# A change to a kernel

A Trainium2 kernel in raw Bass. Each change is traced through the code before it is run; then its result is given, and at the end why.

## The inputs

From the reference program:

~~~python
D_MODEL = 1024
BATCH = 1
SEQ = 2048
DEPTH = 2
CHUNK = 64
N_A_LAYERS = DEPTH // 2
N_B_LAYERS = DEPTH - N_A_LAYERS
RET_HEADS = 4
RET_QK_DIM = D_MODEL // RET_HEADS
RET_V_DIM = 2 * RET_QK_DIM
RET_WIDTH = RET_HEADS * RET_V_DIM
SWA_HEADS = 16
SWA_KV_HEADS = 2
SWA_GROUP = SWA_HEADS // SWA_KV_HEADS
SWA_HEAD_DIM = 64
SWA_WIDTH = SWA_HEADS * SWA_HEAD_DIM
WINDOW = 128
WINDOW_CHUNKS = WINDOW // CHUNK
ROPE_THETA = 10000.0
EPS = 1e-6
NEG_INF = -1e30
kernel_name = "yoco_retention_swa_sink_hybrid"
_drawn_inputs = setup_inputs
def setup_inputs(seed: int = 0) -> dict:
    key = jax.random.key(seed)
    ks = jax.random.split(key, 12)
    f32 = jnp.float32
    x = jax.random.normal(ks[0], (BATCH, SEQ, D_MODEL), f32)
    ret_norm = 1.0 + 0.02 * jax.random.normal(ks[1], (N_A_LAYERS, D_MODEL), f32)
    ret_w_in = jax.random.normal(ks[2], (N_A_LAYERS, D_MODEL, 2 * D_MODEL + 2 * RET_WIDTH), f32) * D_MODEL ** -0.5
    ret_w_out = jax.random.normal(ks[3], (N_A_LAYERS, RET_WIDTH, D_MODEL), f32) * RET_WIDTH ** -0.5
    kv_norm = 1.0 + 0.02 * jax.random.normal(ks[4], (D_MODEL,), f32)
    w_kv = jax.random.normal(ks[5], (D_MODEL, 2 * SWA_KV_HEADS * SWA_HEAD_DIM), f32) * D_MODEL ** -0.5
    swa_norm = 1.0 + 0.02 * jax.random.normal(ks[6], (N_B_LAYERS, D_MODEL), f32)
    swa_w_in = jax.random.normal(ks[7], (N_B_LAYERS, D_MODEL, 2 * SWA_WIDTH), f32) * D_MODEL ** -0.5
    swa_sinks = 2.0 + jax.random.normal(ks[8], (N_B_LAYERS, SWA_HEADS), f32)
    swa_w_out = jax.random.normal(ks[9], (N_B_LAYERS, SWA_WIDTH, D_MODEL), f32) * SWA_WIDTH ** -0.5
    final_norm = 1.0 + 0.02 * jax.random.normal(ks[10], (D_MODEL,), f32)
    return {"x": x, "ret_norm": ret_norm, "ret_w_in": ret_w_in, "ret_w_out": ret_w_out,
            "kv_norm": kv_norm, "w_kv": w_kv, "swa_norm": swa_norm, "swa_w_in": swa_w_in,
            "swa_sinks": swa_sinks, "swa_w_out": swa_w_out, "final_norm": final_norm}
def setup_inputs(seed=0):
    import zlib
    import numpy as np
    out = dict(_drawn_inputs(seed))
    spreads = {}
    factors = {'kv_norm': 8.0, 'swa_norm': 8.0, 'swa_sinks': 8.0, 'final_norm': 2.923}
    for name, (base, spread) in spreads.items():
        noise = np.random.default_rng([zlib.crc32(name.encode()), seed]).standard_normal(out[name].shape)
        drawn = base * np.exp(spread * noise) if base else spread * noise
        out[name] = __import__('jax').numpy.asarray(drawn.astype(out[name].dtype))
    for name, factor in factors.items():
        out[name] = (out[name] * factor).astype(out[name].dtype)
    return out
~~~

## The kernel

This version passes the check below. Parts that the changes do not touch are left out, as marked.

~~~python
from contextlib import ExitStack
import numpy as np
import concourse.bass as bass
from concourse import mybir
F32 = mybir.dt.float32
F32R = mybir.dt.float32r
I32 = mybir.dt.int32
ALU = mybir.AluOpType
ACT = mybir.ActivationFunctionType
AX_X = mybir.AxisListType.X
P = 128
SEQ, D = 2048, 1024
BT = 512
BLOCKS = SEQ // BT
TT = BT // P
KT = D // P
HEADS, DK, DV = 4, 256, 512
RC = 256
SH, SKV, SD = 16, 2, 64
# ... lines 20 to 26 stand in the diff
POST_CHUNKS = 14
KV, Q0, Q1, O0 = 0, 1, 5, 10
GATE_CHUNK = [3, 3, 4, 4, 7, 7, 8, 9]
HALF_CHUNKS = (8, 9)
# ... lines 31 to 33 left out
    def __init__(self, sem, head=0, post=0, unit=1, credit=0):
        self.sem, self.head, self.post = sem, head, post
        self.unit, self.credit = unit, credit
        self.total = HEADS * head + post
class Place:
    def __init__(self, section, b=0, h=None):
        self.section, self.b, self.h = section, b, h
    def __call__(self, c, n):
        if self.section == "start":
            return n * c.unit
        base = c.credit + n
        if self.section == "post":
            base += HEADS * c.head
        assert base > 0
        value = self.b * (c.total * c.unit) + base * c.unit
        if self.section == "head" and c.head:
            value = value + self.h * (c.head * c.unit)
        return value
def build(nc, x, x_t, stream, rope_a, rope_b, mask, ident, ret_cols, gains, sinks, fnorm, out):
    with ExitStack() as ctx:
        def sb(name, shape, dt=F32):
            return ctx.enter_context(nc.sbuf_tensor(name, shape, dt))
        def count(name, **kw):
            return Count(ctx.enter_context(nc.semaphore(name)), **kw)
        ps = ctx.enter_context(nc.psum_tensor("ps", [P, 8, 512], F32))
# ... lines 59 to 63 left out
        hres = sb("hres", [P, TT, D])
        xhi = sb("xhi", [P, KT, BT], F32R)
        xlo = sb("xlo", [P, KT, BT], F32R)
        state = sb("state", [P, HEADS * 2 * DV])
        kwin = sb("kwin", [P, SKV, 10, CH])
        vwin = sb("vwin", [P, 2, 2, TT, P], F32R)
        idt = sb("idt", [P, P])
        ones = sb("ones", [P, P])
        cosa = sb("cosa", [P, 2, BT])
        cosb = sb("cosb", [P, 2, TT * 32])
        tri = sb("tri", [P, 2 * RC])
        rcol = sb("rcol", [P, HEADS * 16])
# ... lines 76 to 89 stand in the diff
        ov2 = sb("ov2", [P, 4])
        ors = sb("ors", [P, 4])
# ... lines 92 to 107 left out
        vhl = [fr[:, 6144 + i * 2048:6144 + (i + 1) * 2048].rearrange("p (t e) -> p t e", t=TT) for i in range(2)]
# ... lines 109 to 112 left out
        ff = sb("ff", [P, 10240])
        rot = ff[:, 0:1024].rearrange("p (d t) -> p d t", d=2)
        sinp = ff[:, 1024:2048].rearrange("p (d t) -> p d t", d=2)
        on = ff[:, 0:2048].rearrange("p (t e) -> p t e", t=TT)
        sg = ff[:, 2048:4096].rearrange("p (t e) -> p t e", t=TT)
# ... lines 118 to 122 left out
        rrow = cosa[:, 0, :]
        rdiag = ff[:, 8704:9216].rearrange("p (t k) -> p t k", t=TT)
        qrot = ff[:, 9216:9728]
        qsin = ff[:, 9728:10240]
# ... lines 127 to 138 stand in the diff
        w_stored = [count(f"w_stored{i}", head=4, post=7, unit=16) for i in range(2)]
        w_used = count("w_used", head=8, post=14, credit=2)
        ropes_loaded = count("ropes_loaded", post=2, unit=16, credit=2)
        x_loaded = count("x_loaded", post=1, unit=16, credit=1)
# ... lines 143 to 161 stand in the diff
        rrow_mm = count("inverse_rms_row", post=1)
# ... lines 163 to 170 left out
        v_hi = count("v_hi", head=4)
        v_lo = count("v_lo", head=4)
# ... lines 173 to 189 left out
        o_rstd = count("o_rstd", head=1)
# ... lines 191 to 194 left out
        g_silu = count("g_silu", head=4)
# ... lines 196 to 214 left out
        q2_tr = count("q_transposed", post=8)
        q2_out = count("q_stored", post=8)
        g2_mm = count("gate_tile", post=3)
        g2_scaled = count("gate_scaled", post=8)
        g2_silu = count("gate_silu", post=8)
        qk = count("qk", post=16)
# ... lines 221 to 238 left out
        h2_add = count("h_added_window", post=8, credit=5)
# ... lines 240 to 246 stand in the diff
            return [w[c % 2].rearrange("p (k n) -> p k n", k=kt) for w in (whi, wlo)]
        def chunk_gain(n):
            c = n - HEADS * HEAD_CHUNKS
            if c < 0 or c >= O0:
                return None
            if c == KV:
                return 1, 0, KT, CHUNK
            if c in (Q0, Q0 + 1, Q1, Q1 + 1):
                return 2, 4 * ((c - Q0) % 2), 4, CHUNK
# ... lines 256 to 264 stand in the diff
                post = n - HEADS * HEAD_CHUNKS
                row = n - (post > HALF_CHUNKS[0])
                first = CHUNK // 2 if post == HALF_CHUNKS[1] else 0
                return stream[row * P:(row + 1) * P, first:first + width(n)]
            def store_chunk(n):
# ... lines 270 to 280 stand in the diff
            for i in range(2):
                sp.wait_ge(w_stored[i].sem, 16 * (BLOCK_CHUNKS // 2))
            def load_split(at, c, src, width):
                sp.wait_ge(w_used.sem, at(w_used, c - 1))
                sp.dma_start(whl[c % 2][:, :, 0:width].bitcast(F32), src).then_inc(w_ready[c % 2].sem, 16)
            with sp.Fori(1, BLOCKS) as b:
# ... lines 287 to 291 left out
                for c in range(POST_CHUNKS):
                    n = HEADS * HEAD_CHUNKS + c
                    load_split(at, c, split_w[n * P:(n + 1) * P, :, 0:width(n)], width(n))
        @block.gpsimd
        def _(pool):
# ... lines 297 to 313 stand in the diff
                if n >= 2:
                    pool.wait_ge(w_stored[n % 2].sem, 16 * (n // 2))
                if chunk_gain(n) is None:
                    ins = pool.tensor_scalar(whi[n % 2], raw[n % 2][:, :], 1.0, 1.0, ALU.mult, ALU.mult)
                else:
                    norm, first_kt, kts, width = chunk_gain(n)
                    hi, src = [v[:, 0:width].rearrange("p (k n) -> p k n", k=kts) for v in (whi[n % 2], raw[n % 2])]
                    for k in range(kts):
# ... lines 322 to 344 stand in the diff
                pe.matmul(dst, lhs[0], rhs[0], start=start, stop=False)
                pe.matmul(dst, lhs[0], rhs[1], start=False, stop=False)
                return pe.matmul(dst, lhs[1], rhs[0], start=False, stop=stop)
            def over_tokens(t, bank, c, width, xs, first_kt, kts, start, stop):
                w = chunk_view(c, kts)
                for k in range(kts):
                    tok = slice(t * P, (t + 1) * P)
                    mm = three(ps[:, bank, 0:width], [v[:, first_kt + k, tok] for v in xs],
                               [v[:, k, 0:width] for v in w], start and k == 0, stop and k == kts - 1)
                return mm
# ... lines 355 to 390 stand in the diff
                            pe.wait_ge(rope_mul.sem, at(rope_mul, t + 2))
                        mm = over_tokens(t, t, 2, DV, xs, 0, 4, True, False)
                    mm.then_inc(w_used.sem, 1)
                    pe.wait_ge(rope_rot.sem, at(rope_rot, 4))
                    pe.wait_ge(h_add.sem, at(h_add, 0))
                    pe.wait_ge(h2_add.sem, at(h2_add, 0))
# ... lines 397 to 469 left out
                    for n in range(2):
                        w_wait(at, 7 + n - 1)
                        w = chunk_view(6 + n, 4)
                        for t in range(TT):
                            pe.wait_ge(yt_lo.sem, at(yt_lo, t + 1))
                            for e in range(4):
                                mm = three(ps[:, 4 * n + t, :], [v[:, e, t * P:(t + 1) * P] for v in ythl],
                                           [v[:, e, :] for v in w], e == 0, e == 3)
# ... lines 478 to 483 stand in the diff
                    if k == 4:
# ... lines 485 to 632 left out
                for n in range(2):
# ... lines 634 to 653 stand in the diff
                act.dma_start(xt[:, 4 * i:4 * i + 4, :],
                              x_t[bass.ds(blk * P, P), i * 4 * BT:(i + 1) * 4 * BT].rearrange("p (k t) -> p k t", k=4)
                              ).then_inc(xt_loaded[i].sem, 16)
            def load_ropes(blk):
                act.dma_start(cosa[:, :, :], rope_a[bass.ds(blk * P, P), :].rearrange("p (a t) -> p a t", a=2)).then_inc(ropes_loaded.sem, 16)
# ... lines 659 to 689 stand in the diff
                    act.wait_ge(rope_rot.sem, at(rope_rot, 2))
                    act.activation(qhl[0], rot, ACT.Copy).then_inc(q_hi.sem, 1)
                    act.wait_ge(rope_rot.sem, at(rope_rot, 4))
                    act.activation(khl[0], krot, ACT.Copy).then_inc(k_hi.sem, 1)
                    act.wait_ge(a_new.sem, at(a_new, 0))
                    act.sem_inc(passed, 1)
                    act.activation(rhl[0].rearrange("p d e -> p (d e)"), st, ACT.Copy, scale=col(12)).then_inc(r_hi.sem, 1)
                    act.wait_ge(kt_mm.sem, at(kt_mm, 1))
                    act.activation(kthl[0].rearrange("p t d -> p (t d)"), ps[:, 6:8, :].rearrange("p a c -> p (a c)"),
                                   ACT.Copy).then_inc(kt_hi.sem, 1)
                    act.wait_ge(s_mm.sem, at(s_mm, 2))
# ... lines 701 to 717 stand in the diff
                                       ACT.Copy).then_inc(yt_hi.sem, 1)
# ... lines 719 to 722 left out
                    for t in range(TT):
                        if t < 3:
# ... lines 725 to 731 stand in the diff
                if first:
# ... lines 733 to 746 stand in the diff
                for t in range(TT):
                    act.activation(vwin[:, 0, 1, t, :], ps[:, t, P:2 * P], ACT.Copy, scale=rstd[:, t:t + 1]).then_inc(v2_hi.sem, 1)
# ... lines 749 to 772 left out
                for s in range(18):
# ... lines 774 to 784 left out
                    if s >= 1 and s < 17:
# ... lines 786 to 788 left out
                        act.activation(pthl[0][:, (s - 1) % 2, :], ps[:, 6, :], ACT.Copy).then_inc(pt_hi.sem, 1)
# ... lines 790 to 792 left out
                    if s in (10, 11):
                        if s == 10:
                            act.wait_ge(y2.sem, at(y2, 16))
# ... lines 796 to 872 stand in the diff
                if chunk_gain(n) is None:
                    ins = dve.tensor_tensor(wlo[n % 2], raw[n % 2][:, :], whi[n % 2].bitcast(F32), ALU.subtract)
                else:
                    norm, first_kt, kts, width = chunk_gain(n)
                    lo, hi, src = [v[:, 0:width].rearrange("p (k n) -> p k n", k=kts) for v in (wlo[n % 2], whi[n % 2], raw[n % 2])]
                    for k in range(kts):
# ... lines 879 to 901 stand in the diff
                    r_flat = [r.rearrange("p d e -> p (d e)") for r in rhl]
                    def rope(n, dst):
                        both = [P, 2, BT]
                        dve.tensor_tensor(rot, ps[:, 2 * n:2 * n + 2, :], cosa[:, 0:1, :].broadcast_to(both), ALU.mult).then_inc(rope_mul.sem, 1)
                        dve.tensor_tensor(sinp, ps[:, 2 * n:2 * n + 2, :], cosa[:, 1:2, :].broadcast_to(both), ALU.mult).then_inc(rope_mul.sem, 1)
# ... lines 907 to 913 stand in the diff
                    dve.wait_ge(q_hi.sem, at(q_hi, 1))
                    less_hi(qhl[1], rot, qhl[0], q_lo)
                    if first:
# ... lines 917 to 924 left out
# ... lines 925 to 930 stand in the diff
                    for c in range(2):
                        dve.wait_ge(s_mm.sem, at(s_mm, c + 1))
                        dve.tensor_tensor(smask[:, c, :], ps[:, 4 + c, :], tri[:, :], ALU.mult).then_inc(s_masked.sem, 1)
# ... lines 934 to 938 left out
                    if first:
# ... lines 940 to 946 stand in the diff
                        dve.scalar_tensor_tensor(st, st, col(12), ps[:, 2 * c:2 * c + 2, :].rearrange("p d e -> p (d e)"),
                                                 ALU.mult, ALU.add).then_inc(a_new.sem, times)
# ... lines 949 to 982 left out
                    def add_to_h(n, t):
# ... lines 984 to 987 left out
                        cols = hres[:, t, n * 512:(n + 1) * 512]
# ... lines 989 to 994 stand in the diff
# ... lines 995 to 1010 left out
                if first:
# ... lines 1012 to 1018 stand in the diff
                dve.tensor_copy(vwin[SD:P, :, 0, 0, :], vwin[SD:P, :, 1, 3, :].bitcast(F32)).then_inc(v_carry.sem, 1)
                for k in range(KT):
                    dve.wait_ge(x_hi.sem, at(x_hi, k + 1))
# ... lines 1022 to 1028 stand in the diff
                spread(rstd, rdiag_done)
# ... lines 1030 to 1158 left out
                for f in range(4, 8):
                    dve.tensor_tensor(sgt[:, f, :], held[:, f - 4, :], sgt[:, f, :], ALU.mult).then_inc(y2_gated.sem, 1)
                for f in range(4, 8):
                    split_y(f)
# ... lines 1163 to 1169 stand in the diff
                    else:
# ... lines 1171 to 1197 stand in the diff
            one_block(BLOCKS - 1, False, True)
# ... lines 1199 to 1209 left out
    mask = (k * P + j <= i).astype(np.float32).reshape(P, 2 * RC)
    cols = np.zeros((P, HEADS, 16))
# ... lines 1212 to 1228 left out
        for base in (2 * D, 2 * D + HEADS * DV):
# ... lines 1230 to 1242 left out
    gains = np.stack([v.reshape(KT, P).T for v in (inputs["ret_norm"][0], inputs["kv_norm"], inputs["swa_norm"][0])], axis=1)
    s = inputs["swa_sinks"][0].reshape(SKV, 2, 2, 2).transpose(3, 1, 2, 0).reshape(2, 1, 8)
    sinks = np.broadcast_to(s, (2, CH, 8)).reshape(P, 2, 4)
# ... lines 1246 to 1262 left out
~~~

## The check

Each version is built for the chip and then run in the instruction-level simulator with its race detector on. The run must end, and the outputs must be finite and agree with the reference within bounds. A version can fail by a data race, a semaphore race, a deadlock, NaN or inf, wrong values, a read of memory that it has not written, or a refusal by the build. The simulator fills memory that was never written with NaN and refuses most reads of bytes that still belong to an earlier tile.

## Change 1, to the kernel above

~~~diff
--- before.py
+++ after.py
@@ -20,7 +20,7 @@
 CH = 64
 NCH = BT // CH
 EPS = 1e-6
-RSQRT_STEPS = 15
+X_ORDER = (4, 5, 6, 7, 0, 1, 2, 3)
 NEG = -1e30
 CHUNK = 2048
 HEAD_CHUNKS = 8
@@ -76,14 +76,15 @@
         gain = sb("gain", [P, 3, KT])
         sink = sb("sink", [P, 2, 4])
         nprev = sb("nprev", [P, 1])
-        mhalf = sb("mhalf", [P, 4])
+        mhalf = sb("mhalf", [P, 16])
         ssq = sb("ssq", [P, 4])
         rstd = sb("rstd", [P, 4])
         ms = sb("ms", [P, 4])
-        nwa = sb("nwa", [P, 4])
-        xms = sb("xms", [P, 4])
+        xssq = sb("xssq", [P, 16])
+        xms = sb("xms", [P, 16])
+        xall = sb("xall", [P, 16])
         xrstd = sb("xrstd", [P, 4])
-        nwb = sb("nwb", [P, 4])
+        vcol = sb("vcol", [P, HEADS, 4])
         bst = sb("bst", [P, TT, 6])
         mv = sb("mv", [P, TT, 2])
         ov = sb("ov", [P, 4])
@@ -127,12 +128,12 @@
         fn = ff[:, 9216:10240]
         xt = ff[:, 0:4096].rearrange("p (k t) -> p k t", k=KT)
         held = ff[:, 0:2048].rearrange("p (f t) -> p f t", f=4)
-        sqacc = ff[:, 8192:8704]
-        xrow = sqacc
-        sqtmp = ff[:, 9216:10240].rearrange("p (a t) -> p a t", a=2)
-        squares = ff[:, 0:4096].rearrange("p (t d) -> p t d", t=TT)
+        squares = ff[:, 4096:8192].rearrange("p (t d) -> p t d", t=TT)
+        xtok = ff[:, 6144:10240].rearrange("p (t d) -> p t d", t=TT)
         consts = count("consts_loaded")
         inits = count("memory_initialised")
+        mhalf_set = count("exponent_set")
+        gain_loaded = count("gains_loaded")
         w_loaded = [count(f"w_loaded{i}", head=4, post=7, unit=16) for i in range(2)]
         w_hi = count("w_hi", head=8, post=14)
         w_ready = [count(f"w_ready{i}", head=4, post=7, unit=16) for i in range(2)]
@@ -143,19 +144,20 @@
         out_stored = count("out_stored", post=4, unit=16, credit=1)
         fn_loaded = count("fn_loaded", post=1, unit=16)
         xt_loaded = [count(f"xt_loaded{i}", post=1, unit=16, credit=1) for i in range(2)]
-        sq_done = count("x_squares", post=8, credit=8)
-        sq_added = count("x_squares_added", post=7, credit=7)
-        ss_mm = count("x_square_sums", post=1, credit=1)
-        xms_done = count("x_mean_squares", post=1, credit=1)
-        xrstd_done = count("x_inverse_rms", post=1, credit=1)
+        xsq_sum = count("x_square_sums", post=1)
+        xtok_loaded = count("x_rows_loaded", post=1, unit=16)
+        xms_done = count("x_mean_squares", post=1)
+        xrstd_done = count("x_inverse_rms", post=1)
         xdiag_done = count("x_inverse_rms_spread", post=1, credit=1)
         xrow_mm = count("x_inverse_rms_row", post=1, credit=1)
-        xrow_done = count("x_inverse_rms_row_stored", post=1, credit=1)
-        xn_done = count("x_normed", post=8, credit=8)
+        ropes_scaled = count("ropes_scaled", post=1, credit=1)
+        vcol_step = count("x_inverse_rms_chosen", post=1, credit=1)
+        vcol_done = count("v_scales", post=1, credit=1)
         x_hi = count("x_hi", post=16, credit=8)
         x_lo = count("x_lo", post=16, credit=8)
         sq_sum = count("sq_sum", post=8)
-        rsqrt_step = count("rsqrt_step", post=2 * RSQRT_STEPS)
+        ms_done = count("mean_squares", post=2)
+        rstd_done = count("inverse_rms", post=2)
         ht_done = count("h_transposed", post=8)
         cosb_scaled = count("cosb_scaled", post=1)
         rdiag_done = count("inverse_rms_spread", post=1)
@@ -240,7 +242,7 @@
         fin = count("final_normed", post=4)
         nprev_set = count("nprev_set", post=1, credit=1)
         credited = [w_used, out_stored, a_new, o_mm, h_add, h2_add, nprev_set]
-        INITS, CONSTS = 7, 5
+        INITS, CONSTS = 6, 4
         passed = ctx.enter_context(nc.semaphore("waits_passed"))
         block = ctx.enter_context(nc.Block())
         def chunk_view(c, kt):
@@ -256,9 +258,7 @@
             return 2, 0, KT, CHUNK // 2 if c in HALF_CHUNKS else CHUNK
         @block.sync
         def _(sp):
-            for dst, src in ((idt[:, :], ident), (tri[:, :], mask), (rcol[:, :], ret_cols),
-                             (gain[:, :, :], gains), (sink[:, :, :], sinks)):
-                sp.dma_start(dst, src).then_inc(consts.sem, 16)
+            sp.dma_start(gain[:, :, :], gains).then_inc(gain_loaded.sem, 16)
             def width(n):
                 return CHUNK // 2 if n - HEADS * HEAD_CHUNKS in HALF_CHUNKS else CHUNK
             def raw_source(n):
@@ -270,11 +270,13 @@
                 sp.wait_ge(w_ready[n % 2].sem, 16 * (n // 2 + 1))
                 sp.dma_start(split_w[n * P:(n + 1) * P, :, 0:width(n)],
                              whl[n % 2][:, :, 0:width(n)].bitcast(F32)).then_inc(w_stored[n % 2].sem, 16)
-            sp.wait_ge(inits.sem, 1)
             for n in range(BLOCK_CHUNKS):
                 if n >= 2:
                     sp.wait_ge(w_ready[n % 2].sem, 16 * (n // 2))
                 sp.dma_start(raw[n % 2][:, 0:width(n)], raw_source(n)).then_inc(w_loaded[n % 2].sem, 16)
+                if n == 0:
+                    for dst, src in ((idt[:, :], ident), (rcol[:, :], ret_cols), (tri[:, :], mask), (sink[:, :, :], sinks)):
+                        sp.dma_start(dst, src).then_inc(consts.sem, 16)
                 if n >= 1:
                     store_chunk(n - 1)
             store_chunk(BLOCK_CHUNKS - 1)
@@ -297,17 +299,18 @@
             for n, c in enumerate(credited):
                 pool.memset(junk[:, n:n + 1], 0.0).then_inc(c.sem, c.credit * c.unit)
             pool.memset(junk[:, len(credited):len(credited) + 1], 0.0).then_inc(inits.sem, 1)
-            pool.memset(mhalf[:, :], -0.5).then_inc(inits.sem, 1)
+            pool.memset(mhalf[:, :], -0.5).then_inc(mhalf_set.sem, 1)
             pool.memset(ones[:, :], 1.0).then_inc(inits.sem, 1)
             pool.memset(nprev[:, :], NEG).then_inc(inits.sem, 1)
-            pool.memset(state[:, :], 0.0).then_inc(inits.sem, 1)
-            pool.memset(kwin[:, :, :, :], 0.0).then_inc(inits.sem, 1)
-            pool.memset(vwin[:, :, :, :, :].bitcast(F32), 0.0).then_inc(inits.sem, 1)
-            pool.wait_ge(inits.sem, INITS)
-            pool.wait_ge(consts.sem, 16 * CONSTS)
-            def x_root(at):
-                pool.wait_ge(xms_done.sem, at(xms_done, 1))
-                pool.tensor_tensor(xrstd[:, :], xms[:, :], mhalf[:, :], ALU.pow).then_inc(xrstd_done.sem, 1)
+            pool.wait_ge(mhalf_set.sem, 1)
+            pool.wait_ge(gain_loaded.sem, 16)
+            def x_root(n):
+                cols = slice(4, 16) if n else slice(0, 4)
+                pool.wait_ge(xms_done.sem, n + 1)
+                pool.tensor_tensor(xall[:, cols], xms[:, cols], mhalf[:, cols], ALU.pow).then_inc(xrstd_done.sem, 1)
+            def h_root(at, n):
+                pool.wait_ge(ms_done.sem, at(ms_done, n))
+                pool.tensor_tensor(rstd[:, :], ms[:, :], mhalf[:, 0:4], ALU.pow).then_inc(rstd_done.sem, 1)
             def round_chunk(n):
                 pool.wait_ge(w_loaded[n % 2].sem, 16 * (n // 2 + 1))
                 pool.wait_ge(w_used.sem, n + 1)
@@ -322,23 +325,37 @@
                         ins = pool.tensor_scalar(hi[:, k, :], src[:, k, :], gain[:, norm, first_kt + k:first_kt + k + 1], 1.0, ALU.mult, ALU.mult)
                 ins.then_inc(w_hi.sem, 1)
             round_chunk(0)
-            x_root(Place("start"))
+            pool.memset(vwin[:, :, :, :, :].bitcast(F32), 0.0).then_inc(inits.sem, 1)
             def o_root(at):
                 pool.wait_ge(o_var.sem, at(o_var, 1))
-                pool.tensor_tensor(ors[:, :], ov2[:, :], mhalf[:, :], ALU.pow).then_inc(o_rstd.sem, 1)
+                pool.tensor_tensor(ors[:, :], ov2[:, :], mhalf[:, 0:4], ALU.pow).then_inc(o_rstd.sem, 1)
             for h in range(HEADS):
                 for c in range(HEAD_CHUNKS):
                     if h > 0 or c > 0:
                         round_chunk(h * HEAD_CHUNKS + c)
+                    if h == 0 and c == 1:
+                        x_root(0)
+                    if h == 3 and c == 6:
+                        x_root(1)
                     if c == 5:
                         o_root(Place("head", 0, h))
             for c in range(POST_CHUNKS):
                 round_chunk(HEADS * HEAD_CHUNKS + c)
-            x_root(Place("post", 0))
-            with pool.Fori(1, BLOCKS) as b:
+                if c == Q0:
+                    h_root(Place("post", 0), 1)
+            h_root(Place("post", 0), 2)
+            with pool.Fori(1, BLOCKS - 1) as b:
                 with pool.Fori(0, HEADS) as h:
                     o_root(Place("head", b, h))
-                x_root(Place("post", b))
+                h_root(Place("post", b), 1)
+                h_root(Place("post", b), 2)
+            with pool.Fori(0, HEADS) as h:
+                o_root(Place("head", BLOCKS - 1, h))
+            at = Place("post", BLOCKS - 1)
+            h_root(at, 1)
+            for t in range(TT):
+                pool.wait_ge(ms_done.sem, at(ms_done, 2 + t))
+                pool.tensor_tensor(rstd[:, t:t + 1], ms[:, t:t + 1], mhalf[:, 0:1], ALU.pow).then_inc(rstd_done.sem, 1)
         @block.tensor
         def _(pe):
             def three(dst, lhs, rhs, start, stop):
@@ -355,36 +372,32 @@
             xs = [xhi, xlo]
             def w_wait(at, c):
                 pe.wait_ge(w_ready[c % 2].sem, at(w_ready[c % 2], c // 2 + 1))
-            def next_square_sums(at):
-                pe.wait_ge(sq_added.sem, at(sq_added, 7))
-                for t in range(TT):
-                    mm = pe.matmul(ps[:, 0, t:t + 1], sqacc[:, t * P:(t + 1) * P], ones[:, 0:1], start=True, stop=True)
-                mm.then_inc(ss_mm.sem, 1)
-            def next_rms_row(at):
+            def next_rms_row(at, bank):
                 pe.wait_ge(xdiag_done.sem, at(xdiag_done, 1))
                 for t in range(TT):
-                    mm = pe.matmul(ps[:, 0, t * P:(t + 1) * P], rdiag[:, t, :], idt[:, :], start=True, stop=True)
+                    mm = pe.matmul(ps[:, bank, t * P:(t + 1) * P], rdiag[:, t, :], idt[:, :], start=True, stop=True)
                 mm.then_inc(xrow_mm.sem, 1)
-            pe.wait_ge(consts.sem, 16 * CONSTS)
-            pe.wait_ge(inits.sem, INITS)
-            next_square_sums(Place("start"))
-            next_rms_row(Place("start"))
             def one_block(b, first, last):
-                with pe.Fori(0, HEADS) as h:
+                def one_head(h, begin=False):
                     at = Place("head", b, h)
                     pe.wait_ge(h_add.sem, at(h_add, -4))
                     pe.wait_ge(h2_add.sem, at(h2_add, -4))
-                    pe.wait_ge(xrow_done.sem, at(xrow_done, 0))
+                    if not begin:
+                        pe.wait_ge(ropes_scaled.sem, at(ropes_scaled, 0))
                     for c in (0, 1):
                         w_wait(at, c)
                         w = chunk_view(c, KT)
-                        for k in range(KT):
+                        for n, k in enumerate(X_ORDER):
                             if c == 0:
-                                pe.wait_ge(x_lo.sem, at(x_lo, k + 1 - KT))
+                                pe.wait_ge(x_lo.sem, at(x_lo, n + 1 - KT))
                             for f in range(2):
                                 mm = three(ps[:, 2 * c + f, :], [v[:, k, f * P:(f + 1) * P] for v in w],
-                                           [v[:, k, :] for v in xs], k == 0, k == KT - 1)
+                                           [v[:, k, :] for v in xs], n == 0, n == KT - 1)
                         mm.then_inc(w_used.sem, 1)
+                        if begin and c == 0:
+                            pe.wait_ge(consts.sem, 16 * CONSTS)
+                            pe.wait_ge(inits.sem, INITS)
+                            next_rms_row(Place("start"), 4)
                     w_wait(at, 3 - 1)
                     for t in range(TT):
                         if t % 2 == 0:
@@ -478,6 +491,10 @@
                             mm.then_inc(out_mm.sem if t < 3 else w_used.sem, 1)
                             if n == 0 and t == 0:
                                 transpose_y(3)
+                if first:
+                    one_head(0, True)
+                with pe.Fori(1 if first else 0, HEADS) as h:
+                    one_head(h)
                 at = Place("post", b)
                 pe.wait_ge(h_add.sem, at(h_add, -4))
                 for k in range(KT):
@@ -634,20 +651,18 @@
                     w_wait(at, O0 + 3 + n - 1)
                     for t in range(TT):
                         window_out(n, 1, t)
-                        if n == 0 and t == 1:
+                        if n == 0 and t == 3 and not last:
                             pe.wait_ge(h2_add.sem, at(h2_add, 1))
-                            next_square_sums(at)
-                        if n == 0 and t == 3:
-                            next_rms_row(at)
+                            next_rms_row(at, 0)
             one_block(0, True, False)
             with pe.Fori(1, BLOCKS - 1) as b:
                 one_block(b, False, False)
             one_block(BLOCKS - 1, False, True)
         @block.scalar
         def _(act):
-            def square_sums(at, first):
+            def square_sums(at, final):
                 for t in range(TT):
-                    if first == 4:
+                    if final:
                         act.wait_ge(h2_add.sem, at(h2_add, 5 + t))
                     act.activation(squares[:, t, :], hres[:, t, :], ACT.Square, accum_out=ssq[:, t:t + 1]).then_inc(sq_sum.sem, 1)
             def load_xt(i, blk):
@@ -659,31 +674,39 @@
                 act.dma_start(cosb[:, :, :], rope_b[bass.ds(blk * P, P), :].rearrange("p (a t) -> p a t", a=2)).then_inc(ropes_loaded.sem, 16)
             def load_x(blk):
                 act.dma_start(hres[:, :, :], x[bass.ds(blk * BT, BT), :].rearrange("(t p) d -> p t d", p=P)).then_inc(x_loaded.sem, 16)
-            def next_squares(at):
-                for n in range(KT):
-                    k = (n + 4) % KT
-                    if k % 4 == 0:
-                        act.wait_ge(xt_loaded[k // 4].sem, at(xt_loaded[k // 4], 1))
-                    if n >= 3:
-                        act.wait_ge(sq_added.sem, at(sq_added, n - 2))
-                    dst = sqacc if n == 0 else sqtmp[:, n % 2, :]
-                    act.activation(dst, xt[:, k, :], ACT.Square).then_inc(sq_done.sem, 1)
-            def next_hi(at):
-                for k in range(KT):
-                    act.wait_ge(xn_done.sem, at(xn_done, k + 1))
+            def next_hi(at, half):
+                act.wait_ge(xt_loaded[half].sem, at(xt_loaded[half], 1))
+                for k in range(4 * half, 4 * half + 4):
                     act.activation(xhi[:, k, :], xt[:, k, :], ACT.Copy, scale=gain[:, 0, k:k + 1]).then_inc(x_hi.sem, 1)
+            def load_rows(blk):
+                act.dma_start(xtok, x[blk * BT:(blk + 1) * BT, :].rearrange("(t p) d -> p t d", p=P)).then_inc(xtok_loaded.sem, 16)
+            def row_squares(blk):
+                act.wait_ge(xtok_loaded.sem, 16 * blk)
+                for t in range(TT):
+                    ins = act.activation(xtok[:, t, :], xtok[:, t, :], ACT.Square, accum_out=xssq[:, 4 * blk + t:4 * blk + t + 1])
+                ins.then_inc(xsq_sum.sem, 1)
             load_xt(1, 0)
             load_xt(0, 0)
-            next_squares(Place("start"))
+            load_x(0)
             load_ropes(0)
-            load_x(0)
+            act.wait_ge(gain_loaded.sem, 16)
+            next_hi(Place("start"), 1)
+            next_hi(Place("start"), 0)
+            act.wait_ge(x_loaded.sem, 16)
+            for t in range(TT):
+                ins = act.activation(squares[:, t, :], hres[:, t, :], ACT.Square, accum_out=xssq[:, t:t + 1])
+            ins.then_inc(xsq_sum.sem, 1)
+            act.wait_ge(xsq_sum.sem, 1)
+            load_rows(1)
             act.wait_ge(consts.sem, 16 * CONSTS)
             act.wait_ge(inits.sem, INITS)
-            next_hi(Place("start"))
+            def store_out(blk):
+                for t in range(TT):
+                    act.wait_ge(fin.sem, Place("post", blk)(fin, t + 1))
+                    act.dma_start(out[bass.ds(blk * BT + t * P, P), :], hres[:, t, :]).then_inc(out_stored.sem, 16)
             def one_block(b, first, last):
-                def one_head(h):
+                def one_head(h, seam=False):
                     at = Place("head", b, h)
-                    n0 = h * HEAD_CHUNKS if first else None
                     col = lambda n: rcol[:, bass.ds(h * 16 + n, 1)]
                     st = state[:, bass.ds(h * (2 * DV), 2 * DV)]
                     act.wait_ge(o_mm.sem, at(o_mm, 0))
@@ -701,17 +724,28 @@
                     for c in range(2):
                         act.wait_ge(s_masked.sem, at(s_masked, c + 1))
                         act.activation(shl[0][:, c].rearrange("p k q -> p (k q)"), smask[:, c, :], ACT.Copy).then_inc(s_hi.sem, 1)
+                    if seam:
+                        store_out(b - 1)
+                    act.wait_ge(vcol_done.sem, at(vcol_done, 0))
                     for t in range(TT):
                         if t < 3:
                             act.wait_ge(v_mm.sem, at(v_mm, t + 1))
                         else:
                             act.wait_ge(w_used.sem, at(w_used, 4))
                         act.sem_inc(passed, 1)
-                        act.activation(vhl[0][:, t, :], ps[:, t, :], ACT.Copy, scale=col(t)).then_inc(v_hi.sem, 1)
+                        act.activation(vhl[0][:, t, :], ps[:, t, :], ACT.Copy, scale=vcol[:, h, t:t + 1]).then_inc(v_hi.sem, 1)
                     act.wait_ge(a_new.sem, at(a_new, 1))
                     act.wait_ge(o_cross.sem, at(o_cross, 1))
                     act.sem_inc(passed, 1)
                     act.activation(rhl[0].rearrange("p d e -> p (d e)"), st, ACT.Copy, scale=col(12)).then_inc(r_hi.sem, 1)
+                    if seam:
+                        act.wait_ge(out_stored.sem, Place("post", b - 1)(out_stored, 4))
+                        load_x(b)
+                    if first and h < BLOCKS - 1:
+                        row_squares(h + 1)
+                        if h + 2 < BLOCKS:
+                            act.wait_ge(xsq_sum.sem, h + 2)
+                            load_rows(h + 2)
                     def yt_to_hi(t):
                         act.wait_ge(yt_mm.sem, at(yt_mm, t + 1))
                         act.activation(ythl[0][:, :, t * P:(t + 1) * P], ps[:, 4 + t, :].rearrange("p (e c) -> p e c", e=4),
@@ -725,7 +759,7 @@
                             act.wait_ge(g_mm.sem, at(g_mm, t + 1))
                         else:
                             act.wait_ge(w_used.sem, at(w_used, 6))
-                        act.activation(sg[:, t, :], ps[:, t, :], ACT.Silu).then_inc(g_silu.sem, 1)
+                        act.activation(sg[:, t, :], ps[:, t, :], ACT.Silu, scale=xrstd[:, t:t + 1]).then_inc(g_silu.sem, 1)
                         if t >= 1:
                             yt_to_hi(t - 1)
                     yt_to_hi(3)
@@ -733,14 +767,14 @@
                     for h in range(HEADS):
                         one_head(h)
                 else:
-                    with act.Fori(0, HEADS) as h:
+                    one_head(0, True)
+                    with act.Fori(1, HEADS) as h:
                         one_head(h)
-                n0 = HEADS * HEAD_CHUNKS
                 at = Place("post", b)
                 for k in range(KT):
                     act.wait_ge(ht_done.sem, at(ht_done, k + 1))
                     act.activation(xhi[:, k, :], ps[:, k, :], ACT.Copy).then_inc(x_hi.sem, 1)
-                square_sums(at, 0)
+                square_sums(at, False)
                 act.activation(kwin[:, :, 5, :], kwin[:, :, 9, :], ACT.Copy).then_inc(k_carry.sem, 1)
                 act.wait_ge(k_parts.sem, at(k_parts, 2))
                 act.wait_ge(v_carry.sem, at(v_carry, 1))
@@ -796,77 +830,54 @@
                         split_y(2 * (s - 10))
                         split_y(2 * (s - 10) + 1)
                     if s == 16:
-                        act.wait_ge(qk.sem, at(qk, 16))
-                        load_xt(1, b + 1)
-                        act.wait_ge(g2_scaled.sem, at(g2_scaled, 8))
-                        load_ropes(b + 1)
+                        if not last:
+                            act.wait_ge(qk.sem, at(qk, 16))
+                            load_xt(1, b + 1)
+                            act.wait_ge(g2_scaled.sem, at(g2_scaled, 8))
+                            load_ropes(b + 1)
+                        act.wait_ge(q2_tr.sem, at(q2_tr, 8))
+                        act.dma_start(fn[:, :], fnorm.partition_broadcast(P)).then_inc(fn_loaded.sem, 16)
                 for f in range(4, 8):
                     act.wait_ge(y2_gated.sem, at(y2_gated, f - 3))
                     split_y(f)
-                load_xt(0, b + 1)
-                next_squares(at)
                 if not last:
-                    next_hi(at)
-                act.wait_ge(sq_added.sem, at(sq_added, 7))
-                act.dma_start(fn[:, :], fnorm.partition_broadcast(P)).then_inc(fn_loaded.sem, 16)
-                square_sums(at, 4)
-                for t in range(TT):
-                    act.wait_ge(fin.sem, at(fin, t + 1))
-                    act.dma_start(out[bass.ds(b * BT + t * P, P), :], hres[:, t, :]).then_inc(out_stored.sem, 16)
-                if not last:
-                    act.wait_ge(out_stored.sem, at(out_stored, 4))
-                    load_x(b + 1)
+                    load_xt(0, b + 1)
+                    next_hi(at, 1)
+                    next_hi(at, 0)
+                square_sums(at, True)
+                if last:
+                    store_out(b)
             one_block(0, True, False)
             with act.Fori(1, BLOCKS - 1) as b:
                 one_block(b, False, False)
             one_block(BLOCKS - 1, False, True)
             act.wait_ge(out_stored.sem, 16 * (1 + 4 * BLOCKS))
-            act.wait_ge(ropes_loaded.sem, 16 * (2 + 2 * BLOCKS))
         @block.vector
         def _(dve):
             def less_hi(dst, src, hi, c):
                 return dve.tensor_tensor(dst, src, hi.bitcast(F32), ALU.subtract).then_inc(c.sem, 1)
             def scaled_less_hi(dst, src, scale, hi, c):
                 return dve.scalar_tensor_tensor(dst, src, scale, hi.bitcast(F32), ALU.mult, ALU.subtract).then_inc(c.sem, 1)
-            def inverse_root(at, n, squares):
-                base = n * RSQRT_STEPS
-                def step(i, ins):
-                    ins.then_inc(rsqrt_step.sem, 1)
-                    dve.wait_ge(rsqrt_step.sem, at(rsqrt_step, base + i))
+            def mean_square(at, n, squares):
                 dve.wait_ge(sq_sum.sem, at(sq_sum, squares))
-                step(1, dve.tensor_scalar(ms[:, :], ssq[:, :], 1.0 / D, EPS, ALU.mult, ALU.add))
-                step(2, dve.tensor_scalar(nwa[:, :].bitcast(I32), ms[:, :].bitcast(I32), 1, None, ALU.logical_shift_right))
-                step(3, dve.tensor_scalar(nwb[:, :].bitcast(I32), nwa[:, :].bitcast(I32), -1.0, float(0x5F3759DF), ALU.mult, ALU.add))
-                for i in range(3):
-                    src, dst = nwb, rstd if i == 2 else nwb
-                    step(4 * i + 4, dve.tensor_tensor(nwa[:, :], src[:, :], src[:, :], ALU.mult))
-                    step(4 * i + 5, dve.tensor_tensor(nwa[:, :], nwa[:, :], ms[:, :], ALU.mult))
-                    step(4 * i + 6, dve.tensor_scalar(nwa[:, :], nwa[:, :], -0.5, 1.5, ALU.mult, ALU.add))
-                    step(4 * i + 7, dve.tensor_tensor(dst[:, :], src[:, :], nwa[:, :], ALU.mult))
-            def add_next_squares(at):
-                for k in range(1, KT):
-                    dve.wait_ge(sq_done.sem, at(sq_done, k + 1))
-                    if k > 1:
-                        dve.wait_ge(sq_added.sem, at(sq_added, k - 1))
-                    dve.tensor_tensor(sqacc, sqacc, sqtmp[:, k % 2, :], ALU.add).then_inc(sq_added.sem, 1)
-            def next_mean_square(at):
-                dve.wait_ge(ss_mm.sem, at(ss_mm, 1))
-                dve.tensor_scalar(xms[:, :], ps[:, 0, 0:4], 1.0 / D, EPS, ALU.mult, ALU.add).then_inc(xms_done.sem, 1)
+                dve.tensor_scalar(ms[:, :], ssq[:, :], 1.0 / D, EPS, ALU.mult, ALU.add).then_inc(ms_done.sem, 1)
             def spread(root, c):
                 dve.tensor_tensor(rdiag, ones[:, :].unsqueeze(1).broadcast_to([P, TT, P]),
                                   root[:, :].unsqueeze(2).broadcast_to([P, TT, P]), ALU.mult).then_inc(c.sem, 1)
-            def spread_next_root(at):
-                dve.wait_ge(xrstd_done.sem, at(xrstd_done, 1))
+            def next_root(at, blk):
+                dve.tensor_copy(xrstd[:, :], xall[:, bass.ds(blk * 4, 4)]).then_inc(vcol_step.sem, 1)
+                dve.wait_ge(vcol_step.sem, at(vcol_step, 1))
+                dve.tensor_tensor(vcol[:, :, :], rcol[:, :].rearrange("p (h c) -> p h c", h=HEADS)[:, :, 0:4],
+                                  xrstd[:, :].unsqueeze(1).broadcast_to([P, HEADS, 4]), ALU.mult).then_inc(vcol_done.sem, 1)
                 spread(xrstd, xdiag_done)
-            def next_norm(at, k):
-                if k == 0:
-                    dve.wait_ge(xrow_mm.sem, at(xrow_mm, 1))
-                    dve.tensor_copy(xrow, ps[:, 0, :]).then_inc(xrow_done.sem, 1)
-                    dve.wait_ge(xrow_done.sem, at(xrow_done, 1))
-                dve.tensor_tensor(xt[:, k, :], xt[:, k, :], xrow, ALU.mult).then_inc(xn_done.sem, 1)
-            def next_lo(at, first, k):
-                dve.wait_ge(x_hi.sem, at(x_hi, first + k + 1))
-                dve.wait_ge(xn_done.sem, at(xn_done, k + 1))
+            def scale_ropes(at, bank):
+                dve.wait_ge(ropes_loaded.sem, at(ropes_loaded, 2))
+                dve.wait_ge(xrow_mm.sem, at(xrow_mm, 1))
+                dve.tensor_tensor(cosa[:, :, :], cosa[:, :, :], ps[:, bank:bank + 1, :].broadcast_to([P, 2, BT]),
+                                  ALU.mult).then_inc(ropes_scaled.sem, 1)
+            def next_lo(at, first, n):
+                k = X_ORDER[n]
+                dve.wait_ge(x_hi.sem, at(x_hi, first + n + 1))
                 scaled_less_hi(xlo[:, k, :], xt[:, k, :], gain[:, 0, k:k + 1], xhi[:, k, :], x_lo)
             def split_chunk(n):
                 dve.wait_ge(w_hi.sem, n + 1)
@@ -879,23 +890,33 @@
                         ins = dve.scalar_tensor_tensor(lo[:, k, :], src[:, k, :], gain[:, norm, first_kt + k:first_kt + k + 1],
                                                        hi[:, k, :].bitcast(F32), ALU.mult, ALU.subtract)
                 ins.then_inc(w_ready[n % 2].sem, 16)
+            dve.memset(state[:, :], 0.0).then_inc(inits.sem, 1)
+            dve.memset(kwin[:, :, :, :], 0.0).then_inc(inits.sem, 1)
             at = Place("start")
-            add_next_squares(at)
+            split_chunk(0)
+            for n in range(KT):
+                next_lo(at, 0, n)
+            dve.wait_ge(xsq_sum.sem, 1)
+            dve.tensor_scalar(xms[:, 0:4], xssq[:, 0:4], 1.0 / D, EPS, ALU.mult, ALU.add).then_inc(xms_done.sem, 1)
+            split_chunk(1)
             dve.wait_ge(consts.sem, 16 * CONSTS)
             dve.wait_ge(inits.sem, INITS)
-            split_chunk(0)
-            next_mean_square(at)
-            spread_next_root(at)
-            next_norm(at, 0)
-            for k in range(KT):
-                if k + 1 < KT:
-                    next_norm(at, k + 1)
-                next_lo(at, 0, k)
+            dve.wait_ge(xrstd_done.sem, 1)
+            next_root(at, 0)
+            scale_ropes(at, 4)
+            def norm_tile(blk, t, roots):
+                dve.wait_ge(rstd_done.sem, Place("post", blk)(rstd_done, roots))
+                dve.scalar_tensor_tensor(hres[:, t, :], hres[:, t, :], rstd[:, t:t + 1], fn[:, :],
+                                         ALU.mult, ALU.mult).then_inc(fin.sem, 1)
+            def final_norm(blk):
+                dve.wait_ge(fn_loaded.sem, Place("post", blk)(fn_loaded, 1))
+                for t in range(TT):
+                    norm_tile(blk, t, 2)
             def one_block(b, first, last):
-                def one_head(h):
+                def one_head(h, seam=False):
                     at = Place("head", b, h)
                     n0 = h * HEAD_CHUNKS if first else None
-                    if first:
+                    if first and h > 0:
                         split_chunk(n0 + 1)
                     col = lambda n, m=1: rcol[:, bass.ds(h * 16 + n, m)]
                     st = state[:, bass.ds(h * (2 * DV), 2 * DV)]
@@ -907,7 +928,7 @@
                         dve.wait_ge(rope_mul.sem, at(rope_mul, 2 * n + 2))
                         dve.tensor_tensor(dst[:, 0, :], rot[:, 0, :], sinp[:, 1, :], ALU.subtract).then_inc(rope_rot.sem, 1)
                         dve.tensor_tensor(dst[:, 1, :], rot[:, 1, :], sinp[:, 0, :], ALU.add).then_inc(rope_rot.sem, 1)
-                    dve.wait_ge(ropes_loaded.sem, at(ropes_loaded, 0))
+                    dve.wait_ge(ropes_scaled.sem, at(ropes_scaled, 0))
                     dve.wait_ge(w_used.sem, at(w_used, 1))
                     rope(0, rot)
                     dve.wait_ge(rope_rot.sem, at(rope_rot, 2))
@@ -925,6 +946,8 @@
                     scaled_less_hi(r_flat[1], st, col(12), r_flat[0], r_lo)
                     if first:
                         split_chunk(n0 + 3)
+                    if seam:
+                        final_norm(b - 1)
                     dve.wait_ge(kt_hi.sem, at(kt_hi, 1))
                     less_hi(kthl[1].rearrange("p t d -> p (t d)"), ps[:, 6:8, :].rearrange("p a c -> p (a c)"),
                             kthl[0].rearrange("p t d -> p (t d)"), kt_lo)
@@ -940,7 +963,7 @@
                         split_chunk(n0 + 4)
                     for t in range(TT):
                         dve.wait_ge(v_hi.sem, at(v_hi, t + 1))
-                        scaled_less_hi(vhl[1][:, t, :], ps[:, t, :], col(t), vhl[0][:, t, :], v_lo)
+                        scaled_less_hi(vhl[1][:, t, :], ps[:, t, :], vcol[:, h, t:t + 1], vhl[0][:, t, :], v_lo)
                     def state_update(c, times=1):
                         dve.wait_ge(u_mm.sem, at(u_mm, c + 1))
                         dve.wait_ge(r_lo.sem, at(r_lo, c + 1))
@@ -989,6 +1012,9 @@
                         dve.tensor_tensor(cols, cols, ps[:, 4 * n + t, :], ALU.add).then_inc(h_add.sem, 1)
                     if first:
                         split_chunk(n0 + 6)
+                    if first and h == 3:
+                        dve.wait_ge(xsq_sum.sem, 4)
+                        dve.tensor_scalar(xms[:, 4:16], xssq[:, 4:16], 1.0 / D, EPS, ALU.mult, ALU.add).then_inc(xms_done.sem, 1)
                     dve.wait_ge(x_loaded.sem, at(x_loaded, 0))
                     gate_y(0)
                     gate_y(1)
@@ -1012,7 +1038,8 @@
                     for h in range(HEADS):
                         one_head(h)
                 else:
-                    with dve.Fori(0, HEADS) as h:
+                    one_head(0, True)
+                    with dve.Fori(1, HEADS) as h:
                         one_head(h)
                 n0 = HEADS * HEAD_CHUNKS
                 at = Place("post", b)
@@ -1022,7 +1049,8 @@
                     less_hi(xlo[:, k, :], ps[:, k, :], xhi[:, k, :], x_lo)
                 if first:
                     split_chunk(n0 + Q0)
-                inverse_root(at, 0, 4)
+                mean_square(at, 1, 4)
+                dve.wait_ge(rstd_done.sem, at(rstd_done, 1))
                 tab = cosb[:, :, :].rearrange("p a (t c) -> p a t c", t=TT)
                 dve.tensor_tensor(tab, tab, rstd[:, :].unsqueeze(1).unsqueeze(3).broadcast_to([P, 2, TT, 32]),
                                   ALU.mult).then_inc(cosb_scaled.sem, 1)
@@ -1163,7 +1191,12 @@
                 if first:
                     split_chunk(n0 + O0 + 2)
                     split_chunk(n0 + O0 + 3)
-                add_next_squares(at)
+                if not last:
+                    if first:
+                        dve.wait_ge(xrstd_done.sem, 2)
+                    next_root(at, b + 1)
+                    for n in range(4):
+                        next_lo(at, 8, n)
                 def add_to_h2(n, t):
                     if t < 3:
                         dve.wait_ge(o2_mm.sem, at(o2_mm, 3 * n + t + 1))
@@ -1171,27 +1204,32 @@
                         dve.wait_ge(w_used.sem, at(w_used, O0 + 3 + n))
                     cols = hres[:, t, n * 512:(n + 1) * 512]
                     dve.tensor_tensor(cols, cols, ps[:, 4 * n + t, :], ALU.add).then_inc(h2_add.sem, 1)
-                add_to_h2(0, 0)
-                add_to_h2(0, 1)
-                next_mean_square(at)
-                spread_next_root(at)
-                add_to_h2(0, 2)
-                add_to_h2(0, 3)
+                for t in range(TT):
+                    add_to_h2(0, t)
+                    if not last:
+                        next_lo(at, 8, 4 + t)
                 if not last:
-                    next_norm(at, 0)
-                for k in range(KT):
-                    if not last:
-                        if k + 1 < KT:
-                            next_norm(at, k + 1)
-                        next_lo(at, 8, k)
-                    if k % 2 == 1:
-                        add_to_h2(1, k // 2)
-                inverse_root(at, 1, 8)
-                dve.wait_ge(h2_add.sem, at(h2_add, 8))
-                dve.wait_ge(fn_loaded.sem, at(fn_loaded, 1))
-                for t in range(TT):
-                    dve.scalar_tensor_tensor(hres[:, t, :], hres[:, t, :], rstd[:, t:t + 1], fn[:, :],
-                                             ALU.mult, ALU.mult).then_inc(fin.sem, 1)
+                    scale_ropes(at, 0)
+                    for t in range(TT):
+                        add_to_h2(1, t)
+                    mean_square(at, 2, 8)
+                else:
+                    def mean_square_of(t):
+                        dve.wait_ge(sq_sum.sem, at(sq_sum, 5 + t))
+                        dve.tensor_scalar(ms[:, t:t + 1], ssq[:, t:t + 1], 1.0 / D, EPS, ALU.mult, ALU.add).then_inc(ms_done.sem, 1)
+                    add_to_h2(1, 0)
+                    add_to_h2(1, 1)
+                    mean_square_of(0)
+                    add_to_h2(1, 2)
+                    mean_square_of(1)
+                    dve.wait_ge(fn_loaded.sem, at(fn_loaded, 1))
+                    norm_tile(b, 0, 2)
+                    add_to_h2(1, 3)
+                    mean_square_of(2)
+                    norm_tile(b, 1, 3)
+                    mean_square_of(3)
+                    norm_tile(b, 2, 4)
+                    norm_tile(b, 3, 5)
             one_block(0, True, False)
             with dve.Fori(1, BLOCKS - 1) as b:
                 one_block(b, False, False)
~~~

### Trace

1. Hunks in order.
- Constants: `RSQRT_STEPS` goes, `X_ORDER` comes.
- Tiles: `mhalf` and `xms` become [128,16]; `xssq`, `xall`, `vcol` are new; `nwa`, `nwb` go.
- Views of `ff`: `sqacc`, `sqtmp`, `xrow` go; `squares` moves to 4096:8192; `xtok` is 6144:10240.
- Semaphores: `mhalf_set`, `gain_loaded`, `xsq_sum`, `xtok_loaded`, `ropes_scaled`, `vcol_*`, `ms_done`, `rstd_done` come; `INITS, CONSTS = 6, 4`.
- sync: gains load first, the other constants after raw chunk 0.
- gpsimd: `x_root(n)`, `h_root`, per-tile roots in the last block; the `state` and `kwin` memsets move to vector.
- tensor: head 0 of block 0 peeled; `next_rms_row` into bank 4 at the start, bank 0 later.
- scalar: row squares through `xtok`, output stores moved to a seam in the next block's head 0, `vcol` and `xrstd` as scales.
- vector: `next_root`, `scale_ropes`, `final_norm` at the seam, a tiled tail in the last block.

2. Space. Removed: 16+16 bytes per partition. Added: `mhalf` +48, `xms` +48, `xssq` 64, `xall` 64, `vcol` 64. Growth is about 256 bytes; small.

3. Initial counts. `inits` gets from gpsimd the junk memset, `ones`, `nprev` and `vwin` (4), and from vector `state` and `kwin` (2): 6 = `INITS`. `consts` gets `idt`, `rcol`, `tri`, `sink`: 4×16 = 64 = `16 * CONSTS`. `mhalf` has its own count, waited by gpsimd, its only reader. `gain` is waited by gpsimd and scalar; vector reads it after `w_hi` in `split_chunk(0)` or after `x_hi`, both behind that wait. These close.

4. Can the start deadlock? The chain is: scalar `next_hi` (8 increments), squares, `xsq_sum` = 1; vector `xms` then `xms_done` = 1; gpsimd `x_root(0)` after `round_chunk(1)`, which needs `w_used` >= 2, covered by credit 2; `xrstd_done` = 1; vector `next_root` and `xdiag_done`; tensor `next_rms_row` after chunk 0. Chunk 0 needs `w_ready[0]` from `split_chunk(0)` and `x_lo` up to 8. Vector issues `split_chunk(0)` and the eight `next_lo` before waiting on anything from tensor. `split_chunk(1)` needs `w_hi` >= 2, which does not depend on the root. No cycle.

5. `x_lo` order. Tensor waits `at(x_lo, n + 1 - KT)`: for block 0, head 0, credit 8 + n + 1 − 8 = n + 1. `next_lo` handles k = 4,5,6,7,0,1,2,3 and scalar fills `xhi` half 1 then half 0. The nth increments name the same k throughout.

6. PSUM bank 4 at the start. `next_rms_row(Place("start"), 4)` writes bank 4 while chunk 1 goes to banks 2 and 3. Vector reads bank 4 in `scale_ropes` before its first `rope`, so a score matmul that depends on roped operands comes after that read. Closed as far as the printed lines go.

7. The `ff` columns at the start, with numbers.
- `xt` 0:4096, read by `next_hi` and `next_lo`.
- `squares` 4096:8192, written by the scalar squares.
- `rdiag` 8704:9216, an unchanged line: `rdiag = ff[:, 8704:9216]...`.
- `xtok` 6144:10240; its t = 2 row is 8192:9216.
So `rdiag` lies inside row t = 2 of `xtok`. Question: is the first load of `xtok` ordered with the first use of `rdiag`?

8. Following the load. Scalar runs `act.wait_ge(xsq_sum.sem, 1)` and then `load_rows(1)`, a DMA into `xtok` that increments `xtok_loaded`. The wait protects `squares` columns 6144:8192 against the scalar's own earlier writes. The printed wait on `xtok_loaded` is `act.wait_ge(xtok_loaded.sem, 16 * blk)` in `row_squares`, reached by scalar late in head 0.

9. Following `rdiag`. Vector waits `xsq_sum` >= 1, writes `xms`, runs `split_chunk(1)`, then waits `consts` 64, `inits` 6 and `xrstd_done` 1, and calls `next_root(at, 0)`. That ends in `spread(xrstd, xdiag_done)`, which writes ff 8704:9216. Tensor then reads it in `next_rms_row`: `ps[:, bank, ...], rdiag[:, t, :], idt`.

Do any of those waits imply the row load has landed? `consts` comes from sync DMAs, `inits` from gpsimd and vector memsets, and `xrstd_done` from gpsimd behind `xms_done`. None includes `xtok_loaded`. `ropes_loaded`, which `scale_ropes` waits on, belongs to earlier DMAs and follows the spread anyway; the Trainium skill's DMA page says completion is not FIFO per issuing engine.

In the other direction, does the load wait for the spread or for `xrow_mm`? Its only guard is `xsq_sum` >= 1, met before vector even computes `xms`. So the DMA's write of ff 8704:9216 is unordered with both the vector write and the tensor read.

10. Consequence. Both sides become eligible after the same `xsq_sum` = 1, and no later edge joins them. If the row data lands after the spread, the diagonal is replaced by x rows and `cosa` is scaled wrongly; if the spread lands last, row t = 2 of block 1 has a wrong sum of squares. The race holds on any schedule because no ordering path exists, whichever lands first.

11. Later row loads, briefly. `load_rows(h + 2)` follows `xsq_sum` >= h + 2, so the squares of the previous rows are finished. The next use of `rdiag` is `spread(rstd, rdiag_done)` in the post part of block 0; vector has by then waited `xsq_sum` >= 4 in head 3, so that later use is ordered. The fault is confined to the start. Any uses of columns 6144:8704 by head views would stand in lines left out, so they are not judged.

12. Block tail. Does `post=2` break in the last block, which raises `ms_done` and `rstd_done` five times? Gpsimd waits `at(ms_done, 2 + t)` up to 5 and vector waits roots 2, 3, 4, 5; no block follows to misread the base. Each `ms` column precedes its root. Closed.

13. Second roots. `xms[:, 4:16]` is written after `xsq_sum` >= 4 and `xms_done` reaches 2. Gpsimd's `x_root(1)` waits 2, after `round_chunk` of head 3 chunk 6, whose `w_hi` is what `split_chunk(n0 + 6)` needs first. `xrstd_done` = 2 is waited in block 0 before `next_root(at, 1)`. Ordered.

14. Seam. `final_norm(b - 1)` raises `fin`, scalar `store_out(b - 1)` waits it, and `load_x(b)` waits `out_stored` before overwriting `hres`; vector waits `x_loaded` before adding. The chain is consistent.

15. Weighing. Counts, starting order and the tail close. What remains is the overlap of `xtok` with `rdiag` in the prologue: an unfinished DMA beside a vector write and a tensor read of the same bytes, with no semaphore between. It is met before the first rope, and the race detector is on. The forecast is a data race; wrong values would be its later effect.

Verdict before the run: it fails with a data race (chance of passing: 4 in 100).

### Result

The version failed with a data race.

~~~text
RaceCondition: Single-core race (core 0)
WRITE(ff) without proper synchronization with prior op WRITE(ff) that updates x_rows_loaded to 16, but this WRITE only waited on x_rows_loaded >= 0. The prior op is SDMA packets on HWDGE queue of Activation (qActDynamicHW) engines 0,1,2,3,4,5,6,7,8,9,10,11,12,13,14,15 (#5 on engine 0).
Prior Instruction I-6266 : ACT DMACopy wait:S[x_square_sums]>=1 out=[dt.float32@ff_set+6144:[[10240, 128], [1024, 4], [1, 1024]]] in=[dt.float32@in_x_set+524288:[[1024, 128], [131072, 4], [1, 1024]]] queue=qActDynamicHW mode=Copy oob_is_err=True cce_op=AluOpType.bypass single_packet=False ant_dge_precooked=True  update:S[x_rows_loaded]+=16
Current Instruction I-7908 : DVE TensorTensor out=[dt.float32@ff_set+8704:[[10240, 128], [1, 512]]] in=[dt.float32@ones_set:[[128, 128], [0, 4], [1, 128]], dt.float32@xrstd_set:[[4, 128], [1, 4], [0, 128]]] op=AluOpType.mult  update:S[x_inverse_rms_spread]++1
~~~

## Trying a fix

Steps 7 to 10 found it: I-6266 is `load_rows(1)` into `xtok` from column 6144, I-7908 the vector's `spread(xrstd, xdiag_done)` at 8704. A repair can hold the load until the tensor has read `rdiag`, which `xrow_mm` reports; step 11's later loads need nothing.

~~~diff
--- before.py
+++ after.py
@@ -698,4 +698,5 @@
             ins.then_inc(xsq_sum.sem, 1)
             act.wait_ge(xsq_sum.sem, 1)
+            act.wait_ge(xrow_mm.sem, 1)
             load_rows(1)
             act.wait_ge(consts.sem, 16 * CONSTS)
~~~

`xrow_mm` reaches 1 after the last diagonal matmul, which follows `xdiag_done`, so the load comes after both the spread and its read. The new risk is a deadlock, but the tensor needs only `x_hi`, `xsq_sum`, the loads and the memsets, all issued by scalar or others before this wait. The next `xrow_mm` increment comes later from the same engine. A hidden overlap with left-out head views in 6144:8704 remains possible. Chance of passing: 88 in 100.

The patched version passed the check.

The run confirms that the wait on `xrow_mm` closes the race and does not deadlock; it was not run on a chip. The patch cures the fault. It gives up overlapping the row load with the first root and its spread. The same pair of lines could likely stand in head 0 ahead of `row_squares(1)`. The forecast's "needs only" is false: the tensor also waits on `x_lo`, `w_ready[0]` and `xdiag_done`, raised by vector.

## Why change 1 failed

The rule is in the Trainium skill's DMA page: only the full completion count shows that the data has landed; here, with a load issued by scalar against a vector write and a tensor read, only a wait orders the other access with it. Before the change no DMA in the printed lines wrote these columns in the prologue, and the scalar's square views missed them too: `sqacc` ended at 8704 and `sqtmp` began at 9216, so `rdiag` lay between them.

A chip would be exposed too (not run): rows landing after the spread and before the matmuls finish reading spoil the diagonal, and a late spread spoils block 1's third row tile.

The trace in hindsight. Steps 7 to 9 decided it: the column overlap, then each wait on both sides. Step 10 is loose in "Both sides become eligible after the same `xsq_sum` = 1": that count alone frees the load, while the spread also needs `consts` 64, `inits` 6 and `xrstd_done` 1. Its sentence that row data landing after the spread leaves `cosa` scaled wrongly is false where the data lands after the last diagonal matmul has read `rdiag`. Step 3 is wrong that vector reads `gain` in `split_chunk(0)`: `chunk_gain(0)` is `None`, so its first read is in `next_lo`, after `x_hi`. The missing edge is unaffected. The counts in steps 3, 4, 5 and 12 are right: 6 inits, 64 for the constants, credit 2, n + 1, and roots 2 to 5. The pass of the patched version bears out steps 4, 13 and 14 for the simulator, with one wait added to step 4's chain; step 6 rested partly on lines left out.

To carry over. When a change adds or moves an access to a view of a shared buffer, compare its column range with every other view in use then, and look for a wait, or a chain of waits, that orders it with each writer of the overlap and, if it writes, with each reader.
